# A change to a kernel

A Trainium2 kernel in raw Bass. Each change is traced through the code before it is run; then its result is given, and at the end why.

## The inputs

From the reference program:

~~~python
D_MODEL = 2048
BATCH = 1
SEQ = 256
DEPTH = 2
N_MIXERS = 2
N_ATTN_LAYERS = (DEPTH + 1) // 2
N_CONV_LAYERS = DEPTH // 2
HEAD_DIM = 128
N_HEADS = D_MODEL // HEAD_DIM
N_KV_HEADS = 4
N_REP = N_HEADS // N_KV_HEADS
IDX_HEADS = 16
IDX_DIM = 64
TOPK_MAX = 256
Q_BLOCK = 128
CONV_WIDTH = 3
FFN_HIDDEN = int(math.ceil(8 * D_MODEL / 3 / 256) * 256)
ROPE_THETA = 10000.0
RMS_EPS = 1e-6
Q_COLS = N_HEADS * HEAD_DIM
KV_COLS = N_KV_HEADS * HEAD_DIM
QI_COLS = IDX_HEADS * IDX_DIM
ATTN_IN_COLS = Q_COLS + 2 * KV_COLS + QI_COLS + IDX_DIM + IDX_HEADS
ATTN_SPLITS = (Q_COLS, Q_COLS + KV_COLS, Q_COLS + 2 * KV_COLS,
               Q_COLS + 2 * KV_COLS + QI_COLS, Q_COLS + 2 * KV_COLS + QI_COLS + IDX_DIM)
kernel_name = "hybrid_dsa_shortconv_swiglu"
_drawn_inputs = setup_inputs
def setup_inputs(seed: int = 0) -> dict:
    key = jax.random.key(seed)
    ks = jax.random.split(key, 16)
    f32 = jnp.float32
    def w(k, shape, fan_in):
        return jax.random.normal(k, shape, f32) * (fan_in ** -0.5)
    def gain(k, shape):
        return 1.0 + 0.02 * jax.random.normal(k, shape, f32)
    na, nc = N_ATTN_LAYERS, N_CONV_LAYERS
    return {
        "x": jax.random.normal(ks[0], (BATCH, SEQ, D_MODEL), f32),
        "attn_norm": gain(ks[1], (na, D_MODEL)),
        "attn_w_in": w(ks[2], (na, D_MODEL, ATTN_IN_COLS), D_MODEL),
        "attn_q_norm": gain(ks[3], (na, HEAD_DIM)),
        "attn_k_norm": gain(ks[4], (na, HEAD_DIM)),
        "attn_w_out": w(ks[5], (na, N_HEADS * HEAD_DIM, D_MODEL), N_HEADS * HEAD_DIM),
        "conv_norm": gain(ks[6], (nc, D_MODEL)),
        "conv_w_in": w(ks[7], (nc, D_MODEL, 3 * D_MODEL), D_MODEL),
        "conv_w": w(ks[8], (nc, CONV_WIDTH, D_MODEL), CONV_WIDTH),
        "conv_w_out": w(ks[9], (nc, D_MODEL, D_MODEL), D_MODEL),
        "ffn_norm": gain(ks[10], (DEPTH, D_MODEL)),
        "ffn_w_gate": w(ks[11], (DEPTH, D_MODEL, FFN_HIDDEN), D_MODEL),
        "ffn_w_up": w(ks[12], (DEPTH, D_MODEL, FFN_HIDDEN), D_MODEL),
        "ffn_w_down": w(ks[13], (DEPTH, FFN_HIDDEN, D_MODEL), FFN_HIDDEN),
    }
def setup_inputs(seed=0):
    import zlib
    import numpy as np
    out = dict(_drawn_inputs(seed))
    spreads = {}
    factors = {'attn_q_norm': 8.0, 'attn_k_norm': 8.0, 'conv_norm': 2.828, 'ffn_norm': 3.277}
    for name, (base, spread) in spreads.items():
        noise = np.random.default_rng([zlib.crc32(name.encode()), seed]).standard_normal(out[name].shape)
        drawn = base * np.exp(spread * noise) if base else spread * noise
        out[name] = jnp.asarray(drawn.astype(out[name].dtype))
    for name, factor in factors.items():
        out[name] = (out[name] * factor).astype(out[name].dtype)
    return out
~~~

## The kernel

This version passes the check below. Parts that the changes do not touch are left out, as marked.

~~~python
from contextlib import ExitStack
import numpy as np
import concourse.bass as bass
from concourse import mybir
from concourse.alu_op_type import AluOpType as ALU
ACT = mybir.ActivationFunctionType
F32 = mybir.dt.float32
F32R = mybir.dt.float32r
AX_X = mybir.AxisListType.X
P = 128
TOK = 256
D = 2048
KT = D // P
HEADS, KV, REP, HD = 16, 4, 4, 128
IH, ID = 16, 64
F = 5632
FT = F // P
# ... lines 18 to 36 left out
AO_DONE = tuple(S_AO + AO_SLOTS.index((j, FRONT_SLOTS - 1)) + 1 for j in range(4))
AO_NORM = (14, 18, 24)
S_GU0 = S_AO + 4 * 8
S_DN0 = S_GU0 + (FT // 4) * 16
S_CV = S_DN0 + 4 * 22
S_CO = S_CV + 4 * 24
S_GU1 = S_CO + 4 * 8
S_DN1 = S_GU1 + (FT // 4) * 16
S_END = S_DN1 + 4 * 22
BLOCKS = FT // 4
# ... lines 47 to 50 left out
def trunk(nc, x, x_turned, attn_w_in, attn_w_out, conv_w_in, conv_w_out, w_gate, w_up, w_down,
          gains, head_gains, conv_taps, tables_h, tables_i, ident, bounds, out):
    with ExitStack() as ctx:
        def sb(name, shape, dt=F32, stack=ctx):
            return stack.enter_context(nc.sbuf_tensor(name, shape, dt))
# ... lines 56 to 60 left out
        xs = sb("xs", [P, KT, 2 * TOK], F32R)
# ... lines 62 to 122 left out
        hs = sb("hs", [P, FT, 2 * TOK], F32R, stack=whole)
        whole.close()
        tail_part = ExitStack()
        sb("hs_but_last_blocks", [P, FT - 8, 2 * TOK], F32R, stack=tail_part)
        sx = sb("sx", [P, 4, 4, TOK], F32R, stack=tail_part)
        tail_part.close()
        conv_part = ExitStack()
        sb("conv_outputs", [P, KT, 2 * TOK], F32R, stack=conv_part)
# ... lines 131 to 135 left out
        def by_rows(buf):
            return buf[:, :, :].rearrange("p (a b) t -> p a (b t)", a=2)
        act_rows, gate_rows, b_rows, junk_rows = (by_rows(buf) for buf in (total, gated, b_part, square))
        scaled = total
# ... lines 140 to 146 stand in the diff
        warm_rows = pt[:, 0:P]
        x_cols = res[:, :, :].rearrange("p a (k t) -> p (a k) t", t=TOK)
        x_squares = (square, cross, sums, gated)
        swapped, roped, squared = (by_rows(buf) for buf in (cross, sums, square))
# ... lines 151 to 160 left out
        slot_used = sem("slot_used")
# ... lines 162 to 178 left out
        hidden_step = sem("hidden_step")
        mixed_hidden_hi = sem("mixed_hidden_hi")
        mixed_hidden_ready = sem("mixed_hidden_ready")
# ... lines 182 to 239 left out
        conv_mixed_ready = sem("conv_mixed_ready")
# ... lines 241 to 263 left out
        def merged(*steps):
            out = {}
            for part_steps in steps:
                for at, some in part_steps.items():
                    out[at] = out.get(at, []) + some
            return out
        X_SUM_BANK = 4
        FRONT_BANKS = ((0, 1), (2, 3))
        SCORE_HEADS = tuple(tuple((0, h // 2, h % 2) if i == 0 else
                                  (1 + (4 * (i - 1) + h) // 6, (4 * (i - 1) + h) % 6 // 2, h % 2) for h in range(4))
                            for i in range(4))
        INDEX_HEADS = tuple(tuple(12 + h if i == 0 else 4 * (i - 1) + h for h in range(4)) for i in range(4))
# ... lines 276 to 291 left out
        def at_slot(steps, b, count=FRONT_SLOTS):
            return {j: steps[b, j] for j in range(count) if (b, j) in steps}
        def in_ao(steps):
            return {FRONT_SLOTS * (b - len(FRONT)) + j: some for (b, j), some in steps.items() if b >= len(FRONT)}
        ROW_BANKS = ((2, 3), (0, 1))
        P1, P2, P3, P4, P5, P6, P7, P8 = 0, 2, 4, 3, 1, 6, 7, 5
        MIXED_PAIRS = (2, 3, 5, 6)
# ... lines 299 to 324 stand in the diff
        def ffn_evicts(layer, i):
            return LAYER_EVICTS * layer + EVICTS * i
        def down_evicts(layer, u):
# ... lines 328 to 335 stand in the diff
            def load(n, pos, rows_of, width):
                k = rows_of.shape[0] // P
                if not isinstance(n, int) or n >= DEEP:
# ... lines 339 to 344 left out
            def load_x(k0, k1, arrived):
                sp.dma_start(x_cols[:, k0:k1, :], x_turned[:, k0:k1, :]).then_inc(arrived, 16)
# ... lines 347 to 414 left out
        def _(pe):
            def stream_rows(n, banks, tiles, operand, ready=None, place=0, after=None, first_half=None):
                for s in range(tiles // 2):
# ... lines 418 to 433 left out
                    mm.then_inc(slot_used, 1)
# ... lines 435 to 452 left out
            def turn_res(q, j):
                pe.wait_ge(res_added, 4 * (q - 1) + j + 1)
                if q == 2:
                    pe.wait_ge(evicted, down_evicts(0, j // 2) + EVICT_NO[P7])
# ... lines 457 to 465 left out
            def front_slot(b, s):
# ... lines 467 to 482 left out
                mm.then_inc(slot_used, 1)
# ... lines 484 to 505 left out
            def turn_heads(done):
# ... lines 507 to 510 left out
                mm.then_inc(done, 1)
# ... lines 512 to 537 left out
            def outputs(p):
# ... lines 539 to 543 left out
                later = heads(pt, 1)
# ... lines 545 to 550 left out
            def ao_slot(at):
# ... lines 552 to 569 left out
                mm.then_inc(slot_used, 1)
# ... lines 571 to 574 left out
            for p in range(KV):
                at = Q_BLOCK + 1 + p
                steps = merged(steps, {(at, 2): [lambda p=p: turn_q(p)], (at, 3): [lambda p=p: logits(p)],
# ... lines 578 to 584 left out
            steps = merged(in_ao(steps), {AO_NORM[j] + 2: [lambda j=j: turn_res(1, j)] for j in range(3)})
# ... lines 586 to 597 left out
            def conv_x_mixed(kp, s, form):
                return sx[:, CONV_PLACE[kp], form, 0:P], sx[:, CONV_PLACE[kp], form, P:TOK]
            def x_mixed(kp, s, form):
                return sx[:, FORM_PLACE[kp], form, 0:P], sx[:, FORM_PLACE[kp], form, P:TOK]
            def x_mixed_last(kp, s, form):
# ... lines 603 to 612 stand in the diff
            def plain_slot(n, j, kp, side, pairs, operand, bank_free, p3_done=None):
                ends = kp == pairs - 1
                pe.wait_ge(lo_done, n + j + 1)
                for a, bank in enumerate(((P2, P4), (P3, P8))[side]):
                    if kp == 0:
                        bank_free(bank)
# ... lines 619 to 623 left out
                mm.then_inc(slot_used, 1)
            def mixed_pair(n, kp, mixed_pairs, count, operand, mixed_operand, bank_free):
                s = mixed_pairs.index(kp)
                first, last = s == 0, s == len(mixed_pairs) - 1
                k1, k2 = 2 * kp, 2 * kp + 1
                g, u = 2 * kp % RING, (2 * kp + 1) % RING
                if first:
                    for bank in (P1, P5):
                        bank_free(bank)
                pe.wait_ge(lo_done, n + 2 * kp + 1)
                product(P1, half(operand, k1, 0), *half_slot(g, 0), first, last)
                product(P2, half(operand, k2, 0), *half_slot(g, 1), False, False).then_inc(slot_used, 1)
                pe.wait_ge(lo_done, n + 2 * kp + 2)
                product(P3, mixed_operand(kp, s, 2), *half_slot(u, 1), False, False)
                product(P5, mixed_operand(kp, s, 0), *half_slot(u, 0), first, last).then_inc(slot_used, 1)
                if first:
                    bank_free(P6)
                    bank_free(P7)
                pe.wait_ge(t_ready, 2 * (count + s) + 1)
                product(P6, mixed_operand(kp, s, 1), t_hi[:, 2, :], t_lo[:, 2, :], first, last).then_inc(t_used, 1)
                pe.wait_ge(t_ready, 2 * (count + s) + 2)
                product(P4, half(operand, k2, 1), t_hi[:, 1, :], t_lo[:, 1, :], False, False)
                product(P7, mixed_operand(kp, s, 3), t_hi[:, 0, :], t_lo[:, 0, :], first, last).then_inc(t_used, 1)
            def evicted_of_ffn(layer, i, bank):
                if bank == P1:
                    pe.wait_ge(p1_taken, LAYER_UNITS * layer + i + 1)
                else:
                    pe.wait_ge(evicted, ffn_evicts(layer, i) + EVICT_NO[bank])
            def evicted_of_down(layer, u, bank):
                if bank == P1:
                    pe.wait_ge(p1_taken, LAYER_UNITS * layer + BLOCKS + u + 1)
                elif bank in (P5, P6, P7):
                    pe.wait_ge(evicted, down_evicts(layer, u) + EVICT_NO[bank])
# ... lines 657 to 662 left out
            def ffn(layer, first, q):
# ... lines 664 to 670 left out
                def body(i, first_time):
                    n = first + 16 * i
                    def free_later(bank):
                        evicted_of_ffn(layer, i - 1, bank)
                        if bank in (P6, P7):
                            pe.wait_ge(hidden_ready, BLOCKS * layer + i)
                    bank_free = free_at_first if first_time else free_later
                    for kp in range(KT // 2):
                        if first_time and kp % 2 == 0:
                            pe.wait_ge(xs_ready, 4 * q + kp // 2 + 1)
                        if kp in mixed_of(i):
# ... lines 682 to 684 left out
                            mixed_pair(n, kp, mixed_of(i), LAYER_MIXED * layer + FFN_MIXED * i, xs,
                                       x_mixed_last if last else x_mixed, bank_free)
                        else:
                            plain_slot(n, 2 * kp, kp, 0, KT // 2, xs, bank_free)
                            if kp == 1 and first_time:
                                turn_res(q, 3)
                            elif kp == 1:
                                turn_hidden(BLOCKS * layer + i - 1)
                            plain_slot(n, 2 * kp + 1, kp, 1, KT // 2, xs, bank_free)
                body(0, True)
                with pe.Fori(1, BLOCKS - 1) as i:
                    body(i, False)
                body(BLOCKS - 1, False)
            def down(layer, first):
                blocks = BLOCKS * (layer + 1)
                for u in range(2):
                    n = first + FT * u
                    def bank_free(bank):
                        if u:
                            evicted_of_down(layer, 0, bank)
                        else:
                            evicted_of_ffn(layer, BLOCKS - 1, bank)
                        if bank in (P6, P7):
                            if u == 0:
                                pe.wait_ge(hidden_ready, blocks)
                            elif layer == 0:
                                pe.wait_ge(xs_ready, 10)
# ... lines 712 to 725 stand in the diff
                            turn_res(2, j // 2)
            ffn(0, S_GU0, 1)
            down(0, S_DN0)
# ... lines 729 to 735 left out
            for i in range(CONV_UNITS):
                n = S_CV + 24 * i
                def bank_free(bank):
# ... lines 739 to 748 left out
                for kp in range(KT // 2):
                    if i == 0 and kp % 2 == 0:
                        pe.wait_ge(xs_ready, 4 * 2 + kp // 2 + 1)
                    if kp in CONV_PAIRS[i]:
# ... lines 753 to 759 stand in the diff
                        plain_slot(n, 2 * kp + side, kp, side, KT // 2, xs, bank_free)
                    if kp < 2 and i == 0:
                        turn_res(2, 2 + kp)
# ... lines 763 to 765 left out
                stream_rows(n + KT, (B_BANK, B_BANK + 1), KT, xs, after={2: [lambda: turn_z(i)]})
            def y_wait(k):
                if k in (0, KT - 4):
                    pe.wait_ge(y_ready, 4 if k else 3)
            for j in range(4):
                if j == 0:
                    pe.wait_ge(evicted, conv_evicts(CONV_UNITS - 1) + EVICT_NO[P2])
# ... lines 773 to 776 left out
                stream_rows(S_CO + 8 * j, ROW_BANKS[j % 2], KT, hs, None if j else y_wait,
                            after={2: [lambda: turn_res(3, j - 1)]} if j else {1: [lambda: turn_b(3)]})
            ffn(1, S_GU1, 3)
            down(1, S_DN1)
        @block.scalar
        def _(act):
            def split(first, slots, per_loop=0, i=0, at=0, after_first=None):
                for j in range(at, at + slots):
# ... lines 785 to 789 left out
                    if first + j >= RING:
                        act.wait_ge(slot_used, n - (RING - 1))
# ... lines 792 to 804 left out
            def forms_high(q, j):
                done = 4 * (q // 2) + j
                act.wait_ge(res_turned, 4 * (q - 1) + j + 1)
                act.wait_ge(mixed_step, 4 * (FFN_MIXED * (q // 2) + sum(map(len, MIXED_BY_CHUNK[:j]))))
# ... lines 809 to 813 left out
                act.wait_ge(x_scaled, 4 * done + 4)
                nc.scalar.activation(xs[:, 4 * j:4 * j + 4, 0:TOK], scaled[:, :, :], ACT.Copy).then_inc(x_hi, 1)
            def mixed_x_high(q, kp):
                act.wait_ge(mixed_step, 4 * (FFN_MIXED * (q // 2) + MIXED_PAIRS.index(kp) + 1))
                nc.scalar.activation(sx[:, FORM_PLACE[kp], :, 0:P], mixed, ACT.Copy).then_inc(mixed_hi, 1)
# ... lines 819 to 827 left out
            def front_split(b, j):
# ... lines 829 to 831 left out
                if n >= RING:
                    act.wait_ge(slot_used, n - (RING - 1))
# ... lines 834 to 849 left out
            def evict(b):
                act.wait_ge(slot_used, FRONT_SLOTS * (b + 1))
# ... lines 852 to 874 left out
            def head_squares(b, sums_of, done):
                act.wait_ge(front_taken, 2 * b + 2)
                for a in range(2):
                    for h in range(4):
                        cols = slice(HD * h, HD * (h + 1))
                        nc.scalar.activation(squared[:, a, cols], rows[:, a, cols], ACT.Square,
                                             accum_out=sums_of[:, a, h:h + 1]).then_inc(done, 1)
# ... lines 882 to 947 left out
            def norm_steps(q, j):
                steps = {4: [lambda: res_square(q, j)], 6: [lambda: forms_high(q, j)]}
                forms = [lambda kp=kp: mixed_x_high(q, kp) for kp in MIXED_BY_CHUNK[j]]
                steps = merged(steps, {9 if j == 3 else 7: forms})
                return steps if j < 3 else merged(steps, {9: [lambda: take_root(q)]})
            def two_norm_steps(j):
                return {4: [lambda: res_square(2, j)], 5: [lambda: res_high(2, j, FFN_TURN)],
                        6: [lambda: res_square(2, j + 1)], 7: [lambda: res_high(2, j + 1, FFN_TURN)]}
            def take_p1(unit, n, mixed_pairs, count):
                act.wait_ge(slot_used, n + 2 * mixed_pairs[-1] + 1)
                act.wait_ge(t_ready, 2 * (count + len(mixed_pairs)))
                nc.scalar.activation(gate_rows[:, 0, :], ps[:, P1, :], ACT.Copy).then_inc(p1_taken, 1)
# ... lines 960 to 978 left out
            def unit_slots(first, slots, mixed_pairs, count, steps, per_loop=0, i=0, between=None):
                for j in range(slots):
                    s = mixed_pairs.index(j // 2) if j // 2 in mixed_pairs else None
                    split(first, 1, per_loop, i, j, None if s is None or j % 2 == 0 else count + s + 1)
                    if s is not None and j % 2:
                        if s == 0 and between is not None:
                            between()
                        mixed_high(count + s)
                    for step in steps.get(j, ()):
                        step()
            def ffn(layer, first, q):
                def unit_steps(i):
                    unit = LAYER_UNITS * layer + i
                    count = LAYER_MIXED * layer + FFN_MIXED * i
                    return {0: [lambda: take_p1(unit, first + 16 * i, mixed_of(i), count)], 2: [lambda: silu(layer, i, q)]}
                def unit(i, steps, between=None):
                    unit_slots(first, 16, mixed_of(i), LAYER_MIXED * layer + FFN_MIXED * i, steps, 16, i, between)
                def move_forms():
                    act.wait_ge(hid_turned, BLOCKS * layer + last)
                    nc.scalar.activation(moved_forms[:, :, :], f32(sx[:, FORM_PLACE[MOVED], :, :]),
                                         ACT.Copy).then_inc(forms_moved, 1)
                def later_unit(i):
                    def between():
# ... lines 1002 to 1004 left out
                        hidden_high(BLOCKS * layer + i - 1, i - 1)
                    unit(i, unit_steps(i - 1), between)
                last = BLOCKS - 1
                unit(0, merged(norm_steps(q, 3), {15: [lambda: act.wait_ge(rs_ready, q)]}))
                act.preload_act_table(ACT.Silu)
                with act.Fori(1, last) as i:
# ... lines 1011 to 1032 stand in the diff
                for j in range(4):
                    steps_between(first, slots, norm_steps(q, j - 1) if j else before, at=slots * j)
            def moved(steps, by):
                return {at + by: some for at, some in steps.items()}
# ... lines 1037 to 1041 left out
            def conv_forms_high(s, kp):
                act.wait_ge(slot_used, S_CV)
                act.wait_ge(conv_step, 4 * s + 4)
                nc.scalar.activation(sx[:, CONV_PLACE[kp], :, 0:P], mixed_hidden, ACT.Copy).then_inc(conv_mixed_hi, 1)
            def b_take(i):
                act.wait_ge(slot_used, S_CV + 24 * i + 24)
# ... lines 1048 to 1058 left out
                                     ACT.Copy).then_inc(z_copied, 1)
            def y_high(i):
                act.wait_ge(y_done, i + 1)
                nc.scalar.activation(hs[:, 4 * i:4 * i + 4, 0:TOK], y_full[:, :, :], ACT.Copy).then_inc(y_hi, 1)
# ... lines 1063 to 1069 stand in the diff
                    def take(i=i, n=n):
                        take_p1(BLOCKS + 2 + i, n, CONV_PAIRS[i], conv_mixed(i))
                    unit_slots(n, 24, CONV_PAIRS[i], conv_mixed(i),
                               merged(before, {16: [take], 18: [lambda i=i: c_scale(i)], 23: [lambda i=i: z_copy(i)]}))
                    before = b_steps(i)
                return before
            steps_between(S_AO, len(AO_SLOTS), merged(last_head_steps, *(moved(norm_steps(1, j), AO_NORM[j]) for j in range(3))))
            before = ffn(0, S_GU0, 1)
            before = down(0, S_DN0, before)
            before = conv(before)
            project(S_CO, 3, KT, before)
            before = ffn(1, S_GU1, 3)
            down(1, S_DN1, before)
        @block.vector
        def _(dve):
            tt = nc.vector.tensor_tensor
            def split(first, slots, per_loop=0, i=0, at=0):
                for j in range(at, at + slots):
# ... lines 1088 to 1090 left out
                    tt(w_lo[:, p, :], stage[:, stage_at(first + j), :], f32(w_hi[:, p, :]), ALU.subtract).then_inc(lo_done, 1)
# ... lines 1092 to 1096 left out
            def front_split(b, j):
# ... lines 1098 to 1100 left out
                tt(w_lo[:, p, 0:w], stage[:, stage_at(n), 0:w], f32(w_hi[:, p, 0:w]), ALU.subtract).then_inc(lo_done, 1)
# ... lines 1102 to 1111 left out
            def add_squares(to, of, done, squared_by):
                dve.wait_ge(res_squared, squared_by)
                if done:
                    dve.wait_ge(squares_added, done)
# ... lines 1116 to 1140 left out
            def mix_x(q, kp):
                s, j = MIXED_PAIRS.index(kp), kp // 2
                if j == 3:
                    dve.wait_ge(t_ready, 2 * (LAYER_MIXED * (q // 2) + 2))
# ... lines 1145 to 1152 left out
                tt(mixed[:, 1, :], mixed[:, 0, :], a11, ALU.subtract).then_inc(mixed_step, 1)
                dve.wait_ge(mixed_step, step + 2)
                tt(mixed[:, 2, :], a12, mixed[:, 1, :], ALU.subtract).then_inc(mixed_step, 1)
                tt(mixed[:, 3, :], a21, a11, ALU.subtract).then_inc(mixed_step, 1)
            def mixed_x_low(q, kp):
                s, j = MIXED_PAIRS.index(kp), kp // 2
                dve.wait_ge(mixed_hi, FFN_MIXED * (q // 2) + s + 1)
# ... lines 1160 to 1164 left out
            def res_add(q, j, n_done):
                dve.wait_ge(slot_used, n_done)
# ... lines 1167 to 1186 left out
            def project(first, q, tiles, before):
                slots = tiles // 2
                for j in range(4):
                    steps_between(first, slots, before, at=slots * j)
                    before = norm_steps(q, j, first + slots * (j + 1))
# ... lines 1192 to 1295 left out
            def out_low(p):
                tiles = slice(4 * p, 4 * p + 4)
                for a in range(2):
                    dve.wait_ge(o_hi, 2 * p + a + 1)
                    tt(hs[:, tiles, TOK + a * P:TOK + (a + 1) * P], ps[:, 4 + a, :].rearrange("p (h q) -> p h q", h=4),
                       f32(hs[:, tiles, a * P:(a + 1) * P]), ALU.subtract).then_inc(o_read, 1)
# ... lines 1302 to 1325 left out
            def take_mixed(unit, count, at):
                dve.wait_ge(t_used, 2 * count)
                dve.wait_ge(p1_taken, unit + 1)
                tt(act_rows[:, 0, :], ps[:, P6, :], gate_rows[:, 0, :], ALU.add).then_inc(evicted, 1)
                dve.wait_ge(evicted, at + 1)
                tt(gate_rows[:, 1, :], ps[:, P7, :], act_rows[:, 0, :], ALU.add).then_inc(evicted, 1)
                dve.wait_ge(evicted, at + 2)
                tt(act_rows[:, 1, :], ps[:, P5, :], gate_rows[:, 1, :], ALU.subtract).then_inc(evicted, 1)
                tt(act_rows[:, 0, :], ps[:, P5, :], act_rows[:, 0, :], ALU.subtract).then_inc(evicted, 1)
            def take_gate(at, n):
                dve.wait_ge(slot_used, n + KT - 1)
                dve.wait_ge(evicted, at + 3)
                tt(gate_rows, gate_rows, ps[:, P2:P4 + 1, :], ALU.add).then_inc(evicted, 1)
            def take_up(at, n):
                dve.wait_ge(slot_used, n + KT)
# ... lines 1341 to 1348 left out
            def hidden_low(units, fb):
                dve.wait_ge(hidden_hi, units + 1)
                tiles = bass.ds(4 * fb, 4)
                tt(hs[:, tiles, TOK:], ps[:, FFN_TURN:FFN_TURN + 2, :].rearrange("p b (m t) -> p (b m) t", m=2),
                   f32(hs[:, tiles, 0:TOK]), ALU.subtract).then_inc(hidden_ready, 1)
            def mix_weights(first, i, j, count):
# ... lines 1355 to 1359 left out
                tt(t_raw[:, 2, :], u1, b22, ALU.subtract).then_inc(t_step, 1)
            def mix_left(first, j, count):
                left = stage[:, stage_at(first + j), :].rearrange("p (k n) -> p k n", k=2)
                dve.wait_ge(t_step, 2 * count + 1)
                tt(t_raw[:, 0:2, :], left, bcast(t_raw[:, 2, :], 2), ALU.subtract).then_inc(t_step, 1)
            def mixed_low(count):
                dve.wait_ge(t_high, 2 * count + 1)
                tt(t_lo[:, 2, :], t_raw[:, 2, :], f32(t_hi[:, 2, :]), ALU.subtract).then_inc(t_ready, 1)
                dve.wait_ge(t_high, 2 * count + 2)
                tt(t_lo[:, 0:2, :], t_raw[:, 0:2, :], f32(t_hi[:, 0:2, :]), ALU.subtract).then_inc(t_ready, 1)
            def unit_slots(first, slots, mixed_pairs, count, steps, per_loop=0, i=0, ahead=None, between=None):
                for j in range(slots):
                    s = mixed_pairs.index(j // 2) if j // 2 in mixed_pairs else None
                    if s is not None and j % 2 == 0:
                        if s == 0 and ahead is not None:
                            ahead()
                        mix_weights(first, i, j, count + s)
                    split(first, 1, per_loop, i, j)
                    if s is not None and j % 2 == 0:
                        mix_left(first, j, count + s)
                    if s is not None and j % 2:
                        if s == 0 and between is not None:
                            between()
                        mixed_low(count + s)
                    for step in steps.get(j, ()):
                        step()
            def ffn(layer, first, q, before):
                done = BLOCKS * layer
                def unit_steps(i):
                    n = first + 16 * i
                    unit = LAYER_UNITS * layer + i
                    at = ffn_evicts(layer, i)
                    return {0: [lambda: take_mixed(unit, LAYER_MIXED * layer + FFN_MIXED * i + len(mixed_of(i)), at),
                                lambda: take_gate(at, n)],
                            1: [lambda: take_up(at, n)],
                            3: [lambda: hid(done + i, q, at)]}
                def unit(i, steps, ahead, between=None):
                    unit_slots(first, 16, mixed_of(i), LAYER_MIXED * layer + FFN_MIXED * i, steps, 16, i, ahead, between)
                def later_unit(i):
                    unit(i, unit_steps(i - 1), lambda: dve.wait_ge(hid_made, 2 * (done + i)),
                         lambda: hidden_low(done + i - 1, i - 1))
                last = BLOCKS - 1
                unit(0, before, lambda: dve.wait_ge(res_squared, 4 + 8 * q))
                with dve.Fori(1, last) as i:
# ... lines 1404 to 1412 stand in the diff
                tt(whole_hidden, f32(hs[:, k1:k1 + 2, 0:TOK]), f32(hs[:, k1:k1 + 2, TOK:]), ALU.add).then_inc(whole_made, 1)
                dve.wait_ge(whole_made, done + 1)
                a11, a21 = (whole_hidden[:, 0, a * P:(a + 1) * P] for a in range(2))
                a12, a22 = (whole_hidden[:, 1, a * P:(a + 1) * P] for a in range(2))
                tt(mixed_hidden[:, 0, :], a21, a22, ALU.add).then_inc(hidden_step, 1)
                dve.wait_ge(hidden_step, 4 * done + 1)
                tt(mixed_hidden[:, 1, :], mixed_hidden[:, 0, :], a11, ALU.subtract).then_inc(hidden_step, 1)
# ... lines 1420 to 1440 stand in the diff
                        tt(columns(u, side), columns(u, side), rows, ALU.add).then_inc(rows_in, 1)
                def add_bank(u, side):
                    dve.wait_ge(rows_in, 4 * layer + 2 * u + side + 1)
                    dve.wait_ge(slot_used, first + FT * (u + 1) - (0 if side else TAIL_PAIRS))
                    b = (P2, P3)[side]
                    tt(columns(u, side), columns(u, side), ps[:, b:b + 2, :], ALU.add).then_inc(part_done, 1)
                def takes(u):
                    return {TAKE_SLOT: [lambda: take(u)], TAKE_SLOT + 1: [lambda: add_rows(u)]}
                def adds(u):
# ... lines 1450 to 1460 stand in the diff
                for a, b in enumerate((P3, P8)):
                    dve.wait_ge(rows_in, 8)
                    if a:
                        dve.wait_ge(slot_used, S_END)
# ... lines 1465 to 1473 left out
            def mix_conv(s, kp):
                k1 = 2 * kp
                dve.wait_ge(res_squared, 4 + 8 + 8)
# ... lines 1477 to 1483 stand in the diff
                a11, a21 = (whole_hidden[:, 0, a * P:(a + 1) * P] for a in range(2))
                a12, a22 = (whole_hidden[:, 1, a * P:(a + 1) * P] for a in range(2))
                tt(mixed_hidden[:, 0, :], a21, a22, ALU.add).then_inc(conv_step, 1)
                dve.wait_ge(conv_step, 4 * s + 1)
                tt(mixed_hidden[:, 1, :], mixed_hidden[:, 0, :], a11, ALU.subtract).then_inc(conv_step, 1)
                dve.wait_ge(conv_step, 4 * s + 2)
                tt(mixed_hidden[:, 2, :], a12, mixed_hidden[:, 1, :], ALU.subtract).then_inc(conv_step, 1)
                tt(mixed_hidden[:, 3, :], a21, a11, ALU.subtract).then_inc(conv_step, 1)
            def conv_forms_low(s, kp):
                dve.wait_ge(conv_mixed_hi, s + 1)
                at = CONV_PLACE[kp]
                tt(sx[:, at, :, P:TOK], mixed_hidden, f32(sx[:, at, :, 0:P]), ALU.subtract).then_inc(conv_mixed_ready, 1)
# ... lines 1496 to 1517 left out
            def conv_low(i):
                dve.wait_ge(y_hi, i + 1)
                tt(hs[:, 4 * i:4 * i + 4, TOK:], y_full[:, :, :], f32(hs[:, 4 * i:4 * i + 4, 0:TOK]),
                   ALU.subtract).then_inc(y_ready, 1)
            def b_steps(i):
                return {0: [lambda: conv_taps(i, 1)], 1: [lambda: conv_taps(i, 2)], 5: [lambda: conv_gate(i)],
                        7: [lambda: conv_low(i)]}
# ... lines 1525 to 1532 stand in the diff
                    at = conv_evicts(i)
                    def take(i=i, n=n, at=at):
                        if i:
                            dve.wait_ge(z_turned, i)
                        take_mixed(BLOCKS + 2 + i, conv_mixed(i + 1), at)
                        take_gate(at, n)
                    unit_slots(n, 24, CONV_PAIRS[i], conv_mixed(i),
                               merged(before, {16: [take], 17: [lambda n=n, at=at: take_up(at, n)],
                                               19: [lambda i=i: z_mult(i)], 23: [lambda i=i: conv_taps(i, 0)]}),
                               ahead=(lambda i=i: dve.wait_ge(z_made, 2 * i)) if i else None)
                    before = b_steps(i)
                return before
            def moved(steps, by):
                return {at + by: some for at, some in steps.items()}
            steps_between(S_AO, len(AO_SLOTS), merged(last_head_steps, *(
                moved(norm_steps(1, j, AO_DONE[j]), AO_NORM[j]) for j in range(3))))
            before = norm_steps(1, 3, AO_DONE[3])
            before = ffn(0, S_GU0, 1, before)
            before = down(0, S_DN0, before)
            before = conv(before)
            before = project(S_CO, 3, KT, before)
            before = ffn(1, S_GU1, 3, before)
            down(1, S_DN1, before)
        @block.gpsimd
        def _(pool):
# ... lines 1558 to 1568 left out
            def ffn(layer, first):
                def unit(i):
                    for s, kp in enumerate(mixed_of(i)):
                        k1 = slice(2 * kp * P, (2 * kp + 1) * P)
                        add_b11(first, 2 * kp + 1, 16, i, w_gate[layer][k1, :][:, bass.ds(WIDE * i, WIDE)],
                                LAYER_MIXED * layer + FFN_MIXED * i + s)
                unit(0)
                with pool.Fori(1, BLOCKS - 1) as i:
                    unit(i)
# ... lines 1578 to 1587 stand in the diff
                for s, kp in enumerate(CONV_PAIRS[i]):
                    k1 = slice(2 * kp * P, (2 * kp + 1) * P)
                    add_b11(S_CV + 24 * i, 2 * kp + 1, 0, 0, conv_w_in[k1, D + WIDE * i:D + WIDE * (i + 1)],
                            conv_mixed(i) + s)
            ffn(1, S_GU1)
            down(1, S_DN1)
def shape_constants():
# ... lines 1595 to 1602 left out
    for a, (c0, c1) in enumerate(COLS):
# ... lines 1604 to 1607 left out
    return table(HD), table(ID), np.eye(P, dtype=np.float32).reshape(P, 1, P), bounds
def kernel(x, attn_norm, attn_w_in, attn_q_norm, attn_k_norm, attn_w_out, conv_norm, conv_w_in, conv_w,
# ... lines 1610 to 1612 left out
    def by_partition(a):
        a = np.asarray(a).reshape(-1, KT, P)
# ... lines 1615 to 1635 left out
~~~

## The check

Each version is built for the chip and then run in the instruction-level simulator with its race detector on. The run must end, and the outputs must be finite and agree with the reference within bounds. A version can fail by a data race, a semaphore race, a deadlock, NaN or inf, wrong values, a read of memory that it has not written, or a refusal by the build. The simulator fills memory that was never written with NaN and refuses most reads of bytes that still belong to an earlier tile. The race detector takes semaphore waits and drains, with what follows from them, as order. Queue order serves between TensorE's matmuls and transposes, except in the row-tile case below; on another engine it does not order a compute instruction's write after an earlier compute instruction's read, whatever the distance. It also counts as data races, when nothing orders them, two engines on one PSUM bank and 32-partition quadrant, reads included; two matmuls from different row tiles of one tiling mode into one bank and quadrant; and two Pool instructions in which different Q7 cores both read or both write the same 16 partitions, the cores being counted from each operand's start partition. A wait on an engine's compute instruction covers its earlier compute instructions. Most reads of SBUF or PSUM bytes last written under another tensor's name are refused, padding included.

## Change 1, to the kernel above

~~~diff
--- before.py
+++ after.py
@@ -140,7 +140,8 @@
         mixed = gated[:, 0:2, :].rearrange("p a (b t) -> p (a b) t", b=2)
         whole_hidden = total[:, 0:2, :]
         mixed_hidden = total[:, 2:4, :].rearrange("p a (b t) -> p (a b) t", b=2)
-        sh = xs[:, KT // 2:, :].rearrange("p k (b t) -> p (k b) t", b=2)
+        sh = xs[:, :, :].rearrange("p k (b t) -> p (k b) t", b=2)
+        hv = hs[:, :, :].rearrange("p k (b t) -> p (k b) t", b=2)
         def f32(ap):
             return ap.bitcast(F32)
         ps = ctx.enter_context(nc.psum_tensor("ps", [P, 8, 512], F32))
@@ -299,26 +300,29 @@
         LAST_MIXED = (2, 5, 6)
         MOVED = 6
         FORM_PLACE = {3: 0, 6: 1, 2: 2, 5: 3}
-        CONV_PLACE = {4: 0, 2: 1, 6: 2}
+        CONV_PLACE = {6: 0, 2: 1, 5: 2, 3: 3}
         MIXED_BY_CHUNK = tuple(tuple(kp for kp in MIXED_PAIRS if kp // 2 == j) for j in range(4))
         EVICTS = 6
         EVICT_NO = {P6: 1, P7: 2, P5: 4, P2: 5, P4: 5, P3: 6, P8: 6}
-        DN_PAIRS = (6, 9, 12, 15, 18)
+        DN_PAIRS = (((6, 8, 11, 13, 16), (6, 8, 9, 11, 13, 14, 16, 18)),
+                    ((6, 8, 10, 12, 14, 16, 18), (2, 4, 6, 8, 10, 12, 14, 16, 18)))
+        DN_FORMS = ({6: 7, 8: 9, 11: 14, 13: 18, 16: 24, 9: FT + 10, 14: FT + 14, 18: FT + 20},
+                    {6: 7, 8: 9, 10: 14, 12: 18, 14: 22, 16: 26, 18: 30, 2: FT + 1, 4: FT + 3})
         TAIL_PAIRS = 3
         DOWN_SLOTS = (*((j // 2, j % 2) for j in range(FT - 2 * TAIL_PAIRS)),
                       *((kp, side) for side in range(2) for kp in range(FT // 2 - TAIL_PAIRS, FT // 2)))
         DOWN_EVICTS = 4
-        CONV_FORMS = (4, 6, 2)
-        FORM_SLOTS = (7, 13, 19, 25, 31)
+        CONV_FORMS = (5, 6, 2, 3)
         TAKE_SLOT = 41
         CONV_UNITS = 4
         LAYER_EVICTS = EVICTS * (BLOCKS + CONV_UNITS) + 2 * DOWN_EVICTS
         LAYER_UNITS = BLOCKS + 2 + CONV_UNITS
-        CONV_PAIRS = ((4, 6), *((2, 4, 6),) * (CONV_UNITS - 1))
+        CONV_PAIRS = ((5, 6), *((2, 3, 5, 6),) * (CONV_UNITS - 1))
         CONV_MIXED = sum(map(len, CONV_PAIRS))
-        FFN_MIXED, DN_MIXED = len(MIXED_PAIRS), len(DN_PAIRS)
+        FFN_MIXED = len(MIXED_PAIRS)
+        DN_MIXED = tuple(sum(map(len, pairs)) for pairs in DN_PAIRS)
         ALL_FFN_MIXED = (BLOCKS - 1) * FFN_MIXED + len(LAST_MIXED)
-        LAYER_MIXED = ALL_FFN_MIXED + 2 * DN_MIXED + CONV_MIXED
+        LAYER_MIXED = ALL_FFN_MIXED + DN_MIXED[0] + CONV_MIXED
         def mixed_of(i):
             return LAST_MIXED if isinstance(i, int) and i == BLOCKS - 1 else MIXED_PAIRS
         TURN_BANK, B_BANK, FFN_TURN = 0, 6, 6
@@ -328,8 +332,26 @@
             return LAYER_EVICTS * layer + EVICTS * BLOCKS + DOWN_EVICTS * u
         def conv_evicts(i):
             return EVICTS * (BLOCKS + i) + 2 * DOWN_EVICTS
+        def down_mixed(layer, u):
+            return LAYER_MIXED * layer + ALL_FFN_MIXED + sum(map(len, DN_PAIRS[layer][:u]))
+        def forms_made(layer, s):
+            return len(DN_FORMS[0]) * layer + s
+        def form_of(layer, kp):
+            return list(DN_FORMS[layer]).index(kp)
+        def form_store(layer, s):
+            if layer:
+                return sh[:, 3 * s:3 * s + 3, :]
+            if s < KT // 3:
+                return sh[:, KT + 3 * s:KT + 3 * s + 3, :]
+            return hv[:, 3 * s - KT + 1:3 * s - KT + 4, :]
+        def form_free(layer, kp):
+            first = S_DN1 if layer else S_DN0
+            s = form_of(layer, kp)
+            if layer == 0 and s >= KT // 3:
+                return first + FT + (3 * s - KT + 3) // 2 + 1
+            return first if kp in DN_PAIRS[layer][0] else first + 2 * kp + 2
         def conv_mixed(i):
-            return ALL_FFN_MIXED + 2 * DN_MIXED + sum(map(len, CONV_PAIRS[:i]))
+            return ALL_FFN_MIXED + DN_MIXED[0] + sum(map(len, CONV_PAIRS[:i]))
         block = ctx.enter_context(nc.Block())
         @block.sync
         def _(sp):
@@ -603,10 +625,11 @@
                 if kp != MOVED:
                     return x_mixed(kp, s, form)
                 return moved_forms[:, form, 0:P], moved_forms[:, form, P:TOK]
-            def hidden_mixed(kp, s, form):
+            def hidden_mixed(layer, kp, form):
                 if form == 3:
                     return half(hs, 2 * kp, 1)
-                return sh[:, 3 * s + form, 0:P], sh[:, 3 * s + form, P:TOK]
+                place = form_store(layer, form_of(layer, kp))
+                return place[:, form, 0:P], place[:, form, P:TOK]
             def half_slot(slot, kk):
                 cols = slice(kk * WIDE, (kk + 1) * WIDE)
                 return w_hi[:, slot, cols], w_lo[:, slot, cols]
@@ -712,14 +735,14 @@
                     if u == 0:
                         pe.wait_ge(hidden_ready, blocks - 1)
                     for j, (kp, side) in enumerate(DOWN_SLOTS):
-                        if kp not in DN_PAIRS:
+                        if kp not in DN_PAIRS[layer][u]:
                             plain_slot(n, j, kp, side, FT // 2, hs, bank_free,
                                        half_made if u and layer and j == FT - 1 else None)
                         elif side == 0:
-                            if u == 0:
-                                pe.wait_ge(mixed_hidden_ready, DN_MIXED * layer + DN_PAIRS.index(kp) + 1)
-                            mixed_pair(n, kp, DN_PAIRS, LAYER_MIXED * layer + ALL_FFN_MIXED + DN_MIXED * u, hs,
-                                       hidden_mixed, bank_free)
+                            if kp not in DN_PAIRS[layer][0] or u == 0:
+                                pe.wait_ge(mixed_hidden_ready, forms_made(layer, form_of(layer, kp) + 1))
+                            mixed_pair(n, kp, DN_PAIRS[layer][u], down_mixed(layer, u), hs,
+                                       lambda kp, s, form: hidden_mixed(layer, kp, form), bank_free)
                         if u == 0 and j == 2:
                             turn_hidden(blocks - 1)
                         if layer == 0 and u and j in (1, 3):
@@ -753,7 +776,7 @@
                         if i == 0:
                             pe.wait_ge(conv_mixed_ready, CONV_PAIRS[0].index(kp) + 1)
                         elif i == 1:
-                            pe.wait_ge(conv_mixed_ready, 3)
+                            pe.wait_ge(conv_mixed_ready, len(CONV_FORMS))
                         mixed_pair(n, kp, CONV_PAIRS[i], conv_mixed(i), xs, conv_x_mixed, bank_free)
                         continue
                     for side in range(2):
@@ -1011,22 +1034,24 @@
                     later_unit(i)
                 later_unit(last)
                 return merged(unit_steps(last), {6: [lambda: hidden_high(BLOCKS * layer + last, last)]})
-            def hidden_forms_high(layer, s):
-                act.wait_ge(slot_used, S_DN1 if layer else S_DN0)
-                act.wait_ge(hidden_step, 4 * (DN_MIXED * layer + s) + 4)
-                nc.scalar.activation(sh[:, 3 * s:3 * s + 3, 0:P], mixed_hidden[:, 0:3, :],
+            def hidden_forms_high(layer, kp):
+                s = form_of(layer, kp)
+                place = form_store(layer, s)
+                act.wait_ge(slot_used, form_free(layer, kp))
+                act.wait_ge(hidden_step, 4 * forms_made(layer, s) + 4)
+                nc.scalar.activation(place[:, :, 0:P], mixed_hidden[:, 0:3, :],
                                      ACT.Copy).then_inc(mixed_hidden_hi, 1)
-                nc.scalar.activation(hs[:, 2 * DN_PAIRS[s], P:TOK], mixed_hidden[:, 3, :],
+                nc.scalar.activation(hs[:, 2 * kp, P:TOK], mixed_hidden[:, 3, :],
                                      ACT.Copy).then_inc(mixed_hidden_hi, 1)
             def down(layer, first, before):
-                def count(u):
-                    return LAYER_MIXED * layer + ALL_FFN_MIXED + DN_MIXED * u
+                pairs = DN_PAIRS[layer]
                 def take(u):
-                    return lambda: take_p1(LAYER_UNITS * layer + BLOCKS + u, first + FT * u, DN_PAIRS, count(u))
-                forms = {at: [lambda s=s: hidden_forms_high(layer, s)] for s, at in enumerate(FORM_SLOTS)}
-                unit_slots(first, FT, DN_PAIRS, count(0), merged(before, forms, {TAKE_SLOT: [take(0)]}))
-                unit_slots(first + FT, FT, DN_PAIRS, count(1),
-                           merged({TAKE_SLOT: [take(1)]}, {} if layer else two_norm_steps(0)))
+                    return lambda: take_p1(LAYER_UNITS * layer + BLOCKS + u, first + FT * u, pairs[u], down_mixed(layer, u))
+                forms = {at + 1: [lambda kp=kp: hidden_forms_high(layer, kp)] for kp, at in DN_FORMS[layer].items()}
+                later = {at - FT: some for at, some in forms.items() if at >= FT}
+                unit_slots(first, FT, pairs[0], down_mixed(layer, 0), merged(before, forms, {TAKE_SLOT: [take(0)]}))
+                unit_slots(first + FT, FT, pairs[1], down_mixed(layer, 1),
+                           merged(later, {TAKE_SLOT: [take(1)]}, {} if layer else two_norm_steps(0)))
                 return merged(two_norm_steps(2), {9: [lambda: take_root(2)]})
             def project(first, q, tiles, before):
                 slots = tiles // 2
@@ -1063,7 +1088,7 @@
             def b_steps(i):
                 return {3: [lambda: b_take(i)], 6: [lambda: y_high(i)]}
             def conv(before):
-                forms = {at: [lambda s=s: conv_forms_high(s, CONV_FORMS[s])] for s, at in enumerate((8, 10, 22))}
+                forms = {at: [lambda s=s: conv_forms_high(s, CONV_FORMS[s])] for s, at in enumerate((8, 10, 21, 22))}
                 before = merged(before, {10: [lambda: act.wait_ge(rs_ready, 2)]}, forms)
                 for i in range(CONV_UNITS):
                     n = S_CV + 24 * i
@@ -1404,9 +1429,9 @@
                     later_unit(i)
                 later_unit(last)
                 return merged(unit_steps(last), {6: [lambda: hidden_low(done + last, last)]})
-            def mix_hidden(layer, s):
-                done = DN_MIXED * layer + s
-                k1 = 2 * DN_PAIRS[s]
+            def mix_hidden(layer, kp):
+                done = forms_made(layer, form_of(layer, kp))
+                k1 = 2 * kp
                 dve.wait_ge(hid_turned, BLOCKS * (layer + 1))
                 if done:
                     dve.wait_ge(mixed_hidden_ready, done)
@@ -1420,21 +1445,25 @@
                 dve.wait_ge(hidden_step, 4 * done + 2)
                 tt(mixed_hidden[:, 2, :], a12, mixed_hidden[:, 1, :], ALU.subtract).then_inc(hidden_step, 1)
                 tt(mixed_hidden[:, 3, :], a21, a11, ALU.subtract).then_inc(hidden_step, 1)
-            def mixed_hidden_low(layer, s):
-                k1 = 2 * DN_PAIRS[s]
-                dve.wait_ge(mixed_hidden_hi, 2 * (DN_MIXED * layer + s) + 2)
-                tt(sh[:, 3 * s:3 * s + 3, P:TOK], mixed_hidden[:, 0:3, :], f32(sh[:, 3 * s:3 * s + 3, 0:P]), ALU.subtract)
+            def mixed_hidden_low(layer, kp):
+                s = form_of(layer, kp)
+                k1 = 2 * kp
+                place = form_store(layer, s)
+                if kp not in DN_PAIRS[layer][0]:
+                    dve.wait_ge(slot_used, form_free(layer, kp))
+                dve.wait_ge(mixed_hidden_hi, 2 * forms_made(layer, s) + 2)
+                tt(place[:, :, P:TOK], mixed_hidden[:, 0:3, :], f32(place[:, :, 0:P]), ALU.subtract)
                 tt(hs[:, k1, TOK + P:], mixed_hidden[:, 3, :], f32(hs[:, k1, P:TOK]),
                    ALU.subtract).then_inc(mixed_hidden_ready, 1)
             def down(layer, first, before):
-                done = LAYER_MIXED * layer + ALL_FFN_MIXED
+                pairs = DN_PAIRS[layer]
                 part_done = out_ready if layer else res_added
                 def columns(u, side):
                     return res[:, :, WIDE * (2 * u + side):WIDE * (2 * u + side + 1)]
                 def take(u):
                     if u and layer == 0:
                         dve.wait_ge(res_squared, 4 + 8 + 4)
-                    take_mixed(LAYER_UNITS * layer + BLOCKS + u, done + DN_MIXED * (u + 1), down_evicts(layer, u))
+                    take_mixed(LAYER_UNITS * layer + BLOCKS + u, down_mixed(layer, u + 1), down_evicts(layer, u))
                 def add_rows(u):
                     dve.wait_ge(evicted, down_evicts(layer, u) + DOWN_EVICTS)
                     for side, rows in enumerate((gate_rows, act_rows)):
@@ -1450,11 +1479,12 @@
                     return {0: [lambda: add_bank(u, 0)], 1: [lambda: add_bank(u, 1)]}
                 def norm(j):
                     return {5: [lambda: res_low(2, j, FFN_TURN)], 7: [lambda: res_low(2, j + 1, FFN_TURN)]}
-                forms = merged({at: [lambda s=s: mix_hidden(layer, s)] for s, at in enumerate(FORM_SLOTS)},
-                               {at + 1: [lambda s=s: mixed_hidden_low(layer, s)] for s, at in enumerate(FORM_SLOTS)})
-                unit_slots(first, FT, DN_PAIRS, done, merged(before, forms, takes(0)))
-                unit_slots(first + FT, FT, DN_PAIRS, done + DN_MIXED,
-                           merged(adds(0), {} if layer else norm(0), takes(1)))
+                forms = merged({at: [lambda kp=kp: mix_hidden(layer, kp)] for kp, at in DN_FORMS[layer].items()},
+                               {at + 1: [lambda kp=kp: mixed_hidden_low(layer, kp)] for kp, at in DN_FORMS[layer].items()})
+                later = {at - FT: some for at, some in forms.items() if at >= FT}
+                unit_slots(first, FT, pairs[0], down_mixed(layer, 0), merged(before, forms, takes(0)))
+                unit_slots(first + FT, FT, pairs[1], down_mixed(layer, 1),
+                           merged(adds(0), later, {} if layer else norm(0), takes(1)))
                 if layer == 0:
                     return merged(adds(1), norm(2), {8: [lambda: ss_sum(2)], 10: [lambda: rs_step(2)]})
                 add_bank(1, 0)
@@ -1477,7 +1507,7 @@
                 dve.wait_ge(xs_ready, 4 * 2 + kp // 2 + 1)
                 if s:
                     dve.wait_ge(conv_mixed_ready, s)
-                if s == 2:
+                if s >= 2:
                     dve.wait_ge(z_turned, 1)
                 tt(whole_hidden, f32(xs[:, k1:k1 + 2, 0:TOK]), f32(xs[:, k1:k1 + 2, TOK:]), ALU.add).then_inc(conv_whole, 1)
                 dve.wait_ge(conv_whole, s + 1)
@@ -1525,8 +1555,9 @@
             def set_zeros():
                 nc.vector.memset(z[:, :, 0:2], 0.0).then_inc(zeros_set, 1)
             def conv(before):
-                forms = merged({at: [lambda s=s: mix_conv(s, CONV_FORMS[s])] for s, at in enumerate((7, 9, 21))},
-                               {at: [lambda s=s: conv_forms_low(s, CONV_FORMS[s])] for s, at in enumerate((8, 10, 22))})
+                forms = merged({at: [lambda s=s: mix_conv(s, CONV_FORMS[s])] for s, at in enumerate((7, 9, 20))},
+                               {at: [lambda s=s: conv_forms_low(s, CONV_FORMS[s])] for s, at in enumerate((8, 10, 21))},
+                               {21: [lambda: mix_conv(3, CONV_FORMS[3])], 22: [lambda: conv_forms_low(3, CONV_FORMS[3])]})
                 before = merged(before, {3: [set_zeros]}, forms)
                 for i in range(CONV_UNITS):
                     n = S_CV + 24 * i
@@ -1578,10 +1609,10 @@
                 unit(BLOCKS - 1)
             def down(layer, first):
                 for u in range(2):
-                    for s, kp in enumerate(DN_PAIRS):
+                    for s, kp in enumerate(DN_PAIRS[layer][u]):
                         k1 = slice(2 * kp * P, (2 * kp + 1) * P)
                         add_b11(first + FT * u, 2 * kp + 1, 0, 0, w_down[layer][k1, 2 * WIDE * u:2 * WIDE * u + WIDE],
-                                LAYER_MIXED * layer + ALL_FFN_MIXED + DN_MIXED * u + s)
+                                down_mixed(layer, u) + s)
             ffn(0, S_GU0)
             down(0, S_DN0)
             for i in range(CONV_UNITS):
~~~

### Trace

1. Hunks in order.
   - `sh` now views all of `xs` (32 rows of 256); new `hv` views `hs` (88 rows).
   - Constants: four conv forms; `DN_PAIRS` per layer and unit; `DN_FORMS` gives the schedule; `DN_MIXED` is now (13, 16).
   - Helpers: `down_mixed`, `forms_made`, `form_of`, `form_store`, `form_free`.
   - PE: `hidden_mixed` operand; waits on `mixed_hidden_ready` and `conv_mixed_ready`.
   - ACT: `hidden_forms_high` by kp, `down` steps, conv forms at 8, 10, 21, 22.
   - DVE: `mix_hidden`, `mixed_hidden_low`, `down`, `mix_conv` wait, conv forms at 7, 9, 20 and 21.
   - Pool: `add_b11` counts.

2. Store bounds. Layer 0, s = 0..4: `sh[16+3s : 19+3s]`, the last being 28..30 of 32. s = 5, 6, 7: `hv[0:3]`, `hv[3:6]`, `hv[6:9]`, which are `hs` tiles 0..4. Layer 1, s = 0..8: `sh[0:27]`. ACT writes `place[:, :, 0:P]`, [P, 3, 128], from `mixed_hidden[:, 0:3, :]` of the same shape. These are views under the names `xs` and `hs`, so a read under another name does not arise.

3. Are `hs` tiles 0..4 free when forms 5..7 are written? `form_free` gives first+FT plus 2, 3, 5 for s = 5, 6, 7. A pair's two slots are two column halves, and each uses both tiles: `half(operand, k1, 0)` and `half(operand, k2, 0)` both use slot `g`. Tile 2 is therefore last read in slot 3 (needing 4), and tile 4 in slot 5 (needing 6). The explicit wait is one short for s = 6 and s = 7.

4. Does something else cover the gap? ACT writes s = 6 at u = 1, j = 15, and s = 7 at j = 21, after its own `split` of that slot, with `act.wait_ge(slot_used, n - (RING - 1))`. Taking n as the global slot, as its test against `first + j` suggests, these give FT+16-RING and FT+22-RING. The first needs RING ≤ 12, the second RING ≤ 16. RING is left out, but a slot is 1024 columns (`WIDE` is one 512-column bank, two per slot), so `w_hi` plus `w_lo` cost 8 KiB per slot. `hs` is 88 KiB and `xs` 32 KiB, and the Trainium skill's SBUF page gives about 208 KiB usable. At that figure the remaining 88 KiB cannot hold 12 slots, so likely RING ≤ 11. The ring wait supplies at least FT+5 and FT+11. The low writes on DVE wait `mixed_hidden_hi`, which follows those ACT waits. The short count costs nothing.

5. The in-place half `hs[:, 2kp, P:TOK]`. For layer 0 kp = 9, 14, 18, unit 0 reads it plainly; every `form_free` is past first+FT. For layer 1 kp = 2, 4 it is first+6 and first+10, exactly both plain slots done (2kp and 2kp+1 hold for kp < 19). DVE has its own `slot_used` wait, and `mixed_hidden_hi` as well. After modification, the mixed product uses only half 0 of k1, both halves of k2, and form 3, so the original half is not missed.

6. Is `xs` free? `form_free` is S_DN0 or S_DN1 for unit-0 forms, after the FFN's reads. In layer 0, unit 1 writes new norms into `xs` tiles 0..7 (j = 0, 1) while forms sit in 8..15: disjoint. Tiles 8..15 are refilled only after `turn_res(2, 2 + kp)` inside conv, after the down matmuls in PE order. Layer 1 has no norm in unit 1.

7. Form order and waits. Layer 0 dict order is 6, 8, 11, 13, 16, 9, 14, 18. In unit 1, PE waits 6, 7, 8 for 9, 14, 18. Layer 1 starts at `forms_made` = 8: seven in unit 0 (9..15), then kp 2 at 16 and kp 4 at 17. Producers lead: kp 2 is mixed at DVE step FT+1, lowered at FT+2, consumed at slot FT+4; kp 4 at FT+3, FT+4, slot FT+8. In unit 0 of layer 1, kp 18 is made at 30 and 31 for slot 36.

8. Can that stall? At FT+1 DVE first runs `add_bank(0, 1)`, waiting `slot_used` first+FT. PE finishes unit 0 on splits already issued. ACT at FT+2 waits `hidden_step`, given at DVE FT+1. No cycle appears.

9. Reuse of `total`. `mixed_hidden` and `whole_hidden` are `act_rows`. The new unit-1 forms write them after `add_rows(0)` read `act_rows` on the same engine, where queue order does not serve. `adds(0)` at steps 0 and 1 waits `rows_in` for both sides, and is merged before `later`, so layer 1's form at step 1 comes after it. On the other side, `take(1)` overwrites after DVE's low reads: `take_mixed` waits `t_used`, and PE's new-form pairs waited `mixed_hidden_ready`. Successive forms are guarded by `dve.wait_ge(mixed_hidden_ready, done)`.

10. PSUM. Layer 1 unit 1 opens mixing at kp = 2; P2, P4, P3 and P8 were started at kp = 0. P1, P5, P6 and P7 use `evicted_of_down(layer, 0, bank)`, all produced by `take(0)` before unit 1. Layer 0 still opens at kp = 6, after `xs_ready` 10 from steps 5 and 7.

11. Counts. Layer 0 mixed pairs: `ALL_FFN_MIXED` + 13 + CONV_MIXED 14; `conv_mixed`, `down_mixed` and `LAYER_MIXED` agree, and ACT, DVE, PE and Pool all take them from the same helpers. `take_mixed` uses `down_mixed(layer, u + 1)`. Pool's slot 2kp+1 reaches 37, still outside the reordered tail.

12. Conv. Place 3 is `sx` tiles 42 and 43 of the `hs` region; writes wait `slot_used` S_CV. The conv buffers start at tile 16; their sizes are left out, but a contiguous run reaching 42 would also cross places 0..2, used before. Unit 0 needs forms 5 and 6 as ready 1 and 2: the order matches. Unit 1 waits 4.

13. Conv step 20 waits `z_turned` 1. DVE's `z_mult(0)` is at 19 and PE turns z after B slot 18, whose splits are issued: no cycle on the printed lines. At 21 DVE lowers form 2 (ACT at 21), then mixes form 3 after `conv_mixed_ready` 3; ACT raises it at 22, DVE lowers it at 22. Unit 1's `take` follows PE's wait on all four. `turn_z` itself is left out.

14. Values: the extra mixed pairs repeat an algebra already used. They may enlarge rounding somewhat; the tolerance is not printed.

15. Forecast: a pass. The riskiest new access is ACT's write of form 6 over `hs` tile 2, whose explicit count is one slot short; `act.wait_ge(slot_used, n - (RING - 1))` in the preceding split closes it given the space bound on RING. The residual risk lies in unseen lines and rounding.

Verdict before the run: it passes the check (chance of passing: 80 in 100).

### Result

The version passed the check. It also gave the right result on a Trainium2 chip.

## Why change 1 passed

A near version read memory that it had not written, or went out of bounds:

~~~text
RuntimeError: Attempt to read data for sbuf tensor hs (id: 58) accessed memory that's potentially conflicting with
  - sx (line 55, 
~~~

From that version to this one:

~~~diff
--- before.py
+++ after.py
@@ -142,4 +142,5 @@
         mixed_hidden = total[:, 2:4, :].rearrange("p a (b t) -> p (a b) t", b=2)
         sh = xs[:, :, :].rearrange("p k (b t) -> p (k b) t", b=2)
+        hv = hs[:, :, :].rearrange("p k (b t) -> p (k b) t", b=2)
         def f32(ap):
             return ap.bitcast(F32)
@@ -304,7 +305,7 @@
         EVICTS = 6
         EVICT_NO = {P6: 1, P7: 2, P5: 4, P2: 5, P4: 5, P3: 6, P8: 6}
-        DN_PAIRS = (((6, 8, 10, 12, 14, 16, 18), (4, 6, 8, 10, 12, 14, 16, 18)),
+        DN_PAIRS = (((6, 8, 11, 13, 16), (6, 8, 9, 11, 13, 14, 16, 18)),
                     ((6, 8, 10, 12, 14, 16, 18), (2, 4, 6, 8, 10, 12, 14, 16, 18)))
-        DN_FORMS = ({6: 7, 8: 9, 10: 14, 12: 18, 14: 22, 16: 26, 18: 30, 4: FT + 2},
+        DN_FORMS = ({6: 7, 8: 9, 11: 14, 13: 18, 16: 24, 9: FT + 10, 14: FT + 14, 18: FT + 20},
                     {6: 7, 8: 9, 10: 14, 12: 18, 14: 22, 16: 26, 18: 30, 2: FT + 1, 4: FT + 3})
         TAIL_PAIRS = 3
@@ -343,5 +344,11 @@
             if s < KT // 3:
                 return sh[:, KT + 3 * s:KT + 3 * s + 3, :]
-            return sx[:, s - KT // 3, 0:3, :]
+            return hv[:, 3 * s - KT + 1:3 * s - KT + 4, :]
+        def form_free(layer, kp):
+            first = S_DN1 if layer else S_DN0
+            s = form_of(layer, kp)
+            if layer == 0 and s >= KT // 3:
+                return first + FT + (3 * s - KT + 3) // 2 + 1
+            return first if kp in DN_PAIRS[layer][0] else first + 2 * kp + 2
         def conv_mixed(i):
             return ALL_FFN_MIXED + DN_MIXED[0] + sum(map(len, CONV_PAIRS[:i]))
@@ -1031,6 +1038,5 @@
                 s = form_of(layer, kp)
                 place = form_store(layer, s)
-                first = S_DN1 if layer else S_DN0
-                act.wait_ge(slot_used, first if kp in DN_PAIRS[layer][0] else first + 2 * kp + 2)
+                act.wait_ge(slot_used, form_free(layer, kp))
                 act.wait_ge(hidden_step, 4 * forms_made(layer, s) + 4)
                 nc.scalar.activation(place[:, :, 0:P], mixed_hidden[:, 0:3, :],
@@ -1445,5 +1451,5 @@
                 place = form_store(layer, s)
                 if kp not in DN_PAIRS[layer][0]:
-                    dve.wait_ge(slot_used, (S_DN1 if layer else S_DN0) + 2 * kp + 2)
+                    dve.wait_ge(slot_used, form_free(layer, kp))
                 dve.wait_ge(mixed_hidden_hi, 2 * forms_made(layer, s) + 2)
                 tt(place[:, :, P:TOK], mixed_hidden[:, 0:3, :], f32(place[:, :, 0:P]), ALU.subtract)
~~~

The riskiest change is where layer 0 keeps its last three forms, s = 5, 6 and 7. `form_store` now returns `hv[:, 3 * s - KT + 1:3 * s - KT + 4, :]`, a view of `hs` itself covering tiles 0 to 4. Those forms (kp 9, 14, 18) are made only in unit 1, when the tiles are dead once both their slots are used.

The near version returned `sx[:, s - KT // 3, 0:3, :]`. `sx` lies over `hs` tiles 36 to 43, two tiles a place. Its s = 5 form (kp 16, at 26 in unit 0) covered tile 36 and half of tile 37, still holding hidden values. The refused read of `hs` is likely `mix_hidden` for kp 18 at 30; the message does not name the instruction. The live values were overwritten too, so a chip would give wrong numbers (not run).

The deciding rule is the checker's: most reads of bytes last written under another tensor's name are refused. The code supplies the overlap.

`form_free` waits for 2, 3 and 5 slots of unit 1; forms 6 and 7 need 4 and 6. ACT's preceding `act.wait_ge(slot_used, n - (RING - 1))` makes up the missing slot.

The trace in hindsight. The forecast was right. Steps 2 to 4 decided it: the new rows lie in `hs` under its own name, and the short counts are covered. Recounted: form 6 at ACT step 15 gets FT+16-RING and needs RING ≤ 12; form 7 at 21 gets FT+22-RING and needs RING ≤ 16; at the page's figure 88 KiB at 8 KiB a slot allows 11. Step 4 bounded RING, which is left out, by space. Steps 6 and 10 rested on left-out norm writes, step 12 on left-out conv buffer sizes, step 13 on the left-out `turn_z`. The pass settles the `xs` and `sx` overlaps, the conv ordering and step 14's rounding for the check; the chip run gave the right result too.

To carry over. When a change moves scratch into a region shared by two tensor names, list the tiles the other name still has to read and place the scratch in dead tiles under the live name. Then recount each release wait against the last slot reading those tiles, including waits already made by earlier instructions on the writing engine.
